# A change to a kernel

A Trainium2 kernel in Tile. Each change is traced through the code before it is run; then its result is given, and at the end why.

## The inputs

From the reference program:

~~~python
D_MODEL = 2048
BATCH = 1
SEQ = 512
DEPTH = 1
MIX_WIDTH = D_MODEL
ATTN_WIDTH = MIX_WIDTH // 2
LRU_WIDTH = MIX_WIDTH - ATTN_WIDTH
HEAD_DIM = 64
N_Q_HEADS = ATTN_WIDTH // HEAD_DIM
N_KV_HEADS = 4
Q_PER_KV = N_Q_HEADS // N_KV_HEADS
WINDOW = 128
BLOCK = 128
ROPE_THETA = 10000.0
LRU_BLOCK = 64
N_LRU_BLOCKS = LRU_WIDTH // LRU_BLOCK
CONV_WIDTH = 4
CONV_PAD_LEFT = 2
CONV_PAD_RIGHT = CONV_WIDTH - 1 - CONV_PAD_LEFT
LRU_C = 8.0
PEER_HEADS = 8
PEER_QDIM = 256
PEER_HALF = PEER_QDIM // 2
N_KEYS = 128
N_EXPERTS = N_KEYS * N_KEYS
PEER_TOPK = 16
PEER_CHUNK = 128
EPS = 1e-6
NEG = -1e30
Q_COLS = N_Q_HEADS * HEAD_DIM
KV_COLS = N_KV_HEADS * HEAD_DIM
IN_COLS = Q_COLS + 2 * KV_COLS + 2 * LRU_WIDTH
kernel_name = "hymba_swa_rglru_peer_encoder"
~~~

The reference program's inputs, by name, type and shape:

~~~text
x: float32 [1, 512, 2048]
g_mix: float32 [1, 2048]
w_in: float32 [1, 2048, 3584]
sink: float32 [1, 16]
conv_w: float32 [1, 4, 1024]
conv_b: float32 [1, 1024]
fwd_wa: float32 [1, 16, 64, 64]
fwd_ba: float32 [1, 1024]
fwd_wx: float32 [1, 16, 64, 64]
fwd_bx: float32 [1, 1024]
fwd_lam: float32 [1, 1024]
bwd_wa: float32 [1, 16, 64, 64]
bwd_ba: float32 [1, 1024]
bwd_wx: float32 [1, 16, 64, 64]
bwd_bx: float32 [1, 1024]
bwd_lam: float32 [1, 1024]
g_attn_out: float32 [1, 1024]
g_lru_out: float32 [1, 1024]
w_out: float32 [1, 2048, 2048]
g_ffn: float32 [1, 2048]
w_pq: float32 [1, 2048, 2048]
sub_k1: float32 [1, 8, 128, 128]
sub_k2: float32 [1, 8, 128, 128]
u_emb: float32 [1, 16384, 2048]
v_emb: float32 [1, 16384, 2048]
g_final: float32 [2048]
~~~

## The kernel

This version passes the check below. Parts that the changes do not touch are left out, as marked.

~~~python
from contextlib import ExitStack
import numpy as np
import concourse.bass as bass
import concourse.tile as tile
from concourse import mybir
from concourse._compat import with_exitstack
F32 = mybir.dt.float32
F32R = mybir.dt.float32r
I32 = mybir.dt.int32
U32 = mybir.dt.uint32
AF = mybir.ActivationFunctionType
ALU = mybir.AluOpType
AX = mybir.AxisListType
PSUM = bass.MemoryType.PSUM
DRAM = bass.MemoryType.DRAM
S = 512
D = 2048
KD = D // 128
NT = S // 128
EPS = 1e-6
NEG = -1e30
# ... lines 22 to 24 left out
NH = 8
TOPK = 16
NSLOT = NH * TOPK
NBLK = 128
GRP = 4
NG = NBLK // GRP
DT = 3
DW = DT * 128
TB = 32
NTB = DW // TB
C_GMIX = 0
# ... lines 36 to 41 left out
C_GB = 112
# ... lines 43 to 67 left out
):
    nc = tc.nc
    V, A, P, T = nc.vector, nc.scalar, nc.gpsimd, nc.tensor
    def pool(name, bufs=1, side="left", **kw):
        es = ExitStack()
        p = es.enter_context(tc.tile_pool(name=name, bufs=bufs, side=side, reuse_waits="tile", **kw))
        ctx.callback(es.close)
        return p, es.close
    ctx.enter_context(tc.manual_schedule())
    const, _ = pool("const")
    rawp, _ = pool("raw", bufs=2)
    hip, _ = pool("hi", bufs=2)
    lop, _ = pool("lo", bufs=2)
    stat, _ = pool("stat", bufs=2)
    psA = ctx.enter_context(tc.tile_pool(name="psA", bufs=4, space=PSUM))
    psB = ctx.enter_context(tc.tile_pool(name="psB", bufs=2, space=PSUM))
    psC = ctx.enter_context(tc.tile_pool(name="psC", bufs=2, space=PSUM))
    dram = ctx.enter_context(tc.tile_pool(name="dram", bufs=1, space=DRAM))
    gd = dram.tile([128, NTB, NBLK, TB], F32, name="gd")
    id_sb = const.tile([128, 128], F32, name="id_sb")
    io_sb = const.tile([128, 128], F32, name="io_sb")
    eps_sb = const.tile([128, 1], F32, name="eps_sb")
    cols_sb = const.tile([128, NCOL], F32, name="cols_sb")
    def col(c):
        return cols_sb[:, c:c + 1]
    srcs = []
    for ct in range(8):
# ... lines 95 to 97 left out
        for kq in range(4):
            srcs.append((w2[c, kq], "p k c -> p (k c)"))
    for half in (1, 0):
        for c in range(4):
            for kq in range(2):
                srcs.append((w_out[c, 2 * half + kq], "p k c -> p (k c)"))
    for c in range(4):
        for kq in range(4):
            srcs.append((w_pq[c, kq], "p k c -> p (k c)"))
    vv = v_emb.rearrange("(g j e) (c n) -> g c e j n", j=GRP, e=128, n=512)
    def usrc(g):
# ... lines 109 to 120 stand in the diff
        raw = rawp.tile([128, D], F32, tag="raw", name="raw")
        if how == "v":
            nc.sync.dma_start(out=raw.rearrange("p (j n) -> p j n", j=GRP), in_=src)
        elif how is None:
# ... lines 125 to 141 stand in the diff
    def mm3(ps, ah, al, bh, bl, first, last):
        T.matmul(ps, ah, bh, start=first, stop=False)
        T.matmul(ps, ah, bl, start=False, stop=False)
        T.matmul(ps, al, bh, start=False, stop=last)
    def rstd_of(ssq, n, w=1):
        r = stat.tile([128, w], F32, tag=f"rstd{w}", name="rstd")
        A.activation(out=r, in_=ssq, func=AF.Sqrt, scale=1.0 / n, bias=eps_sb)
        V.reciprocal(out=r, in_=r)
# ... lines 150 to 168 stand in the diff
    V.memset(xrp, 0.0)
    for g in gwt:
        V.memset(g, 0.0)
    def load_gw(ct):
        t = gwt[ct % 2]
# ... lines 174 to 198 stand in the diff
    lam = cols_sb[:, C_LAM:C_LAM + 16]
    nl = lru2.tile([128, 16], F32, name="nl")
    sg = lru2.tile([128, 16], F32, name="sg")
    t1 = lru2.tile([128, 16], F32, name="t1")
    t2 = lru2.tile([128, 16], F32, name="t2")
    V.tensor_scalar(out=nl, in0=lam, scalar1=-1.0, scalar2=None, op0=ALU.mult)
    V.tensor_tensor(sg, lam, nl, op=ALU.min)
    A.activation(out=sg, in_=sg, func=AF.Sigmoid)
    V.tensor_scalar(out=t1, in0=sg, scalar1=-1.0, scalar2=2.0, op0=ALU.mult, op1=ALU.add)
    V.reciprocal(out=t1, in_=t1)
    V.tensor_tensor(t1, t1, sg, op=ALU.mult)
    V.tensor_tensor(t2, t1, t1, op=ALU.mult)
    V.tensor_scalar(out=sp4, in0=t2, scalar1=1.0 / 17, scalar2=None, op0=ALU.mult)
    for n in (15, 13, 11, 9, 7, 5, 3):
        V.scalar_tensor_tensor(out=sp4, in0=sp4, scalar=1.0 / n, in1=t2, op0=ALU.add, op1=ALU.mult)
    V.scalar_tensor_tensor(out=sp4, in0=sp4, scalar=1.0, in1=t1, op0=ALU.add, op1=ALU.mult)
    V.tensor_scalar(out=nl, in0=nl, scalar1=0.0, scalar2=None, op0=ALU.max)
    V.scalar_tensor_tensor(out=sp4, in0=sp4, scalar=2.0, in1=nl, op0=ALU.mult, op1=ALU.add)
    V.tensor_scalar(out=sp4, in0=sp4, scalar1=4.0, scalar2=None, op0=ALU.mult)
    def proj_cm():
        hi, lo = take()
        ps = psB.tile([128, S], F32, tag="B", name="ps_cm")
        for k in range(KD):
# ... lines 222 to 285 stand in the diff
            else:
# ... lines 287 to 335 stand in the diff
    P.dma_start(out=sink_sb, in_=sink.to_broadcast([128, NQ]))
    def do_rope(src, nh, tt, dst):
        def bc(i):
            return rope_sb[:, i, tt, :].unsqueeze(1).to_broadcast([128, nh, 32])
        s4 = src.rearrange("p (h two d) -> p h two d", two=2, d=32)
        x1, x2 = s4[:, :, 0, :], s4[:, :, 1, :]
        a = rop.tile([128, nh, 32], F32, tag="ra", name="ra")
        b = rop.tile([128, nh, 32], F32, tag="rb", name="rb")
        V.tensor_tensor(a, x1, bc(0), op=ALU.mult)
        P.tensor_tensor(b, x2, bc(1), op=ALU.mult)
        V.tensor_tensor(dst[:, :, 0:32], a, b, op=ALU.subtract)
        a2 = rop.tile([128, nh, 32], F32, tag="ra", name="ra2")
        b2 = rop.tile([128, nh, 32], F32, tag="rb", name="rb2_")
        V.tensor_tensor(a2, x2, bc(0), op=ALU.mult)
        P.tensor_tensor(b2, x1, bc(1), op=ALU.mult)
        V.tensor_tensor(dst[:, :, 32:64], a2, b2, op=ALU.add)
    def transposes(src, n, dst):
        pt = psC.tile([128, 512], F32, tag="C", name="pt")
# ... lines 354 to 357 left out
        s = rop.tile([128, 512], F32, tag="st", name="st_k", bufs=4)
        A.activation(out=s[:, 0:256], in_=ps[:, 0:256], func=AF.Copy, scale=rstd[:, tt:tt + 1])
        A.activation(out=vt[:, tt, :], in_=ps[:, 256:512], func=AF.Copy, scale=rstd[:, tt:tt + 1])
# ... lines 361 to 367 left out
        s = rop.tile([128, 512], F32, tag="st", name="st_q", bufs=4)
        A.activation(out=s, in_=ps, func=AF.Copy, scale=rstd8[:, tt:tt + 1])
# ... lines 370 to 375 left out
    _, ps = next(gen)
    todo = [k_evac(tt, ps[tt]) for tt in range(NT)]
    for c in (0, 1):
        gen = piece(4, xsl(xh), xsl(xl))
        late = []
        for kq, ps in gen:
# ... lines 382 to 388 left out
        todo = [q_evac(c, tt, ps[tt]) for tt in range(NT)]
# ... lines 390 to 393 left out
    x2p, _ = pool("x2")
    yta, yta_close = pool("yta")
    att, att_close = pool("att", bufs=2, side="right")
    att1, att1_close = pool("att1", bufs=1, side="right")
    x2 = x2p.tile([128, NT, D], F32, name="x2")
    yah = yta.tile([128, 8, S], F32R, name="yah")
# ... lines 400 to 425 stand in the diff
        V.tensor_tensor(es, skv, m, op=ALU.subtract)
        V.tensor_scalar(out=m, in0=m, scalar1=-1.0, scalar2=None, op0=ALU.mult)
        A.activation(out=es, in_=es, func=AF.Exp)
        for hh in range(2):
            A.activation(out=s[:, hh, 0:nk], in_=s[:, hh, 0:nk], func=AF.Exp, bias=m[:, hh:hh + 1],
                         accum_out=den[:, hh:hh + 1])
        V.tensor_tensor(den, den, es, op=ALU.add)
        V.reciprocal(out=den, in_=den)
        return n, pr, s, den, k0, nk
    def att_pv(n, pr, s, den, k0, nk):
        nb = nk // 128
        pts = []
        for hh in range(2):
            pt = psC.tile([128, 512], F32, tag="C", name="pt_att")
            for b in range(nb):
                T.transpose(pt[:, b * 128:(b + 1) * 128], s[:, hh, b * 128:(b + 1) * 128], id_sb)
            p = att.tile([128, 384], F32, tag=f"p{hh}", name=f"p{hh}")
            A.copy(p[:, 0:nk], pt[:, 0:nk])
            pts.append(p)
        ps = psB.tile([128, 512], F32, tag="B", name="ps_o")
        kv = pr // 2
        for hh in range(2):
            for b in range(nb):
                T.matmul(ps[:, hh * 64:hh * 64 + 64], pts[hh][:, b * 128:(b + 1) * 128],
                         vt[:, k0 + b, kv * 64:kv * 64 + 64], start=(b == 0), stop=(b == nb - 1))
        if pr == 0:
            y_cur[n] = att1.tile([128, 8, 2, HD], F32, tag="ya", name="y_att")
        V.tensor_tensor(y_cur[n][:, pr], ps[:, 0:128].rearrange("p (a b) -> p a b", a=2),
# ... lines 454 to 464 stand in the diff
                T.transpose(pt[:, j * 128:(j + 1) * 128], y[:, (4 * q + j) * 128:(4 * q + j + 1) * 128], id_sb)
            for j in range(4):
                k = 4 * q + j
                pj = pt[:, j * 128:(j + 1) * 128]
                d = slice(n * 128, (n + 1) * 128)
                A.activation(out=yah[:, k, d], in_=pj, func=AF.Copy, scale=col(C_GA + k))
# ... lines 471 to 493 stand in the diff
        ps = [psA.tile([128, 512], F32, tag="A", name=f"ps_l{tt}") for tt in range(NT)]
        for kq in range(2):
            hi, lo = take()
            for kk in range(4):
                k = 4 * kq + kk
                cc = slice(kk * 512, (kk + 1) * 512)
                for tt in range(NT):
# ... lines 501 to 509 stand in the diff
    ytl_close()
    xnp, _ = pool("xn", side="right")
# ... lines 512 to 542 stand in the diff
                T.transpose(pt[:, j * 128:(j + 1) * 128], xn[:, (4 * q + j) * 128:(4 * q + j + 1) * 128], id_sb)
            if tt == 0:
                hd, ld = H0[:, 4 * q:4 * q + 4, :], L0[:, 4 * q:4 * q + 4, :]
            else:
                d = slice((tt - 1) * 128, tt * 128)
                hd, ld = H1[:, 4 * q:4 * q + 4, d], L1[:, 4 * q:4 * q + 4, d]
# ... lines 549 to 555 stand in the diff
    P.dma_start(out=sk_sb, in_=sk)
    io16 = io_sb[:, 0:16].unsqueeze(1).to_broadcast([128, 32, 16])
    def route_pe(c, tt, q):
        qt = rt1.tile([128, 4, 128], F32, tag="qt", name="qt")
        transposes(q, 4, qt)
        ps = psB.tile([128, 512], F32, tag="B", name="ps_sc")
        for j in range(4):
            T.matmul(ps[:, j * 128:(j + 1) * 128], qt[:, j, :], sk_sb[:, 4 * c + j, :], start=True, stop=True)
        sc = rt2.tile([128, 4, 128], F32, tag="sc", name="sc")
        A.copy(sc.rearrange("p a b -> p (a b)"), ps)
        return sc
    def top16(src, val, ind):
        V.max(out=val[:, 0:8], in_=src)
        V.max_index(out=ind[:, 0:8], in_max=val[:, 0:8], in_values=src)
# ... lines 570 to 576 stand in the diff
        for j in range(4):
            top16(sc[:, j, :], tv[:, j, :], ti[:, j, :])
        V.tensor_copy(tf, ti)
        cand = rt1.tile([128, 2, 256], F32, tag="cand", name="cand")
        v4 = tv.rearrange("p (h s) k -> p h s k", s=2)
        for h in range(2):
            V.tensor_tensor(cand[:, h, :].rearrange("p (a b) -> p a b", a=16),
                            v4[:, h, 0, :].unsqueeze(2).to_broadcast([128, 16, 16]),
                            v4[:, h, 1, :].unsqueeze(1).to_broadcast([128, 16, 16]), op=ALU.add)
        pos = rt2.tile([128, 2, 16], U32, tag="pos", name="pos")
        h0 = 2 * c * 16
        for h in range(2):
            top16(cand[:, h, :], gts[:, tt, h0 + 16 * h:h0 + 16 * h + 16], pos[:, h, :])
        pa = rt2.tile([128, 2, 32], U32, tag="pa", name="pa")
        pf = rt2.tile([128, 2, 32], F32, tag="pf", name="pf")
        pos2 = pos.rearrange("p a b -> p (a b)")
# ... lines 593 to 627 stand in the diff
        V.tensor_reduce(out=sm, in_=g3, op=ALU.max, axis=AX.X)
        V.tensor_tensor(g3, g3, sm.unsqueeze(2).to_broadcast([128, NH, TOPK]), op=ALU.subtract)
        A.activation(out=gts[:, tt, :], in_=gts[:, tt, :], func=AF.Exp)
# ... lines 631 to 637 stand in the diff
    V.scalar_tensor_tensor(out=ef, in0=i1f[:, 0, :], scalar=128.0, in1=i2f[:, 0, :], op0=ALU.mult, op1=ALU.add)
    V.tensor_copy(idx, ef)
    rt2_close()
    rt1_close()
# ... lines 642 to 648 stand in the diff
        pt = psC.tile([128, 512], F32, tag="C", name="pt_l")
        for j, src in enumerate((i1f, i2f, gts)):
            T.transpose(pt[:, j * 128:(j + 1) * 128], src[:, tt, :], id_sb)
        A.copy(lt.rearrange("p a b -> p (a b)"), pt[:, 0:384])
        return lt
    def g_tokens():
        for tt in range(1, NT):
            lt = g_lists(tt)
            for tb in range(128 // TB):
# ... lines 658 to 702 stand in the diff
    def gather_gen():
        a_t, w_t = {}, {}
        def u_step(h, k):
            s = h * TOPK + k
            if k == 0:
                a_t[h] = sml.tile([128, TOPK], F32, tag="act", name="act")
            g = gat.tile([128, D], F32, tag="gat", name="gu")
            P.indirect_dma_start(out=g, out_offset=None, in_=u_emb,
                                 in_offset=bass.IndirectOffsetOnAxis(ap=idx[:, s:s + 1], axis=0))
            V.scalar_tensor_tensor(out=g, in0=g, scalar=1.0, in1=xn0, op0=ALU.mult, op1=ALU.mult,
                                   accum_out=a_t[h][:, k:k + 1])
# ... lines 714 to 720 left out
            g = gat.tile([128, D], F32, tag="gat", name="gv")
# ... lines 722 to 736 left out
    def load_g(g):
        t = wp.tile([128, NTB, GRP, TB], F32, tag="G", name="G", bufs=1)
        nc.sync.dma_start(out=t, in_=gd[:, :, g * GRP:(g + 1) * GRP, :])
        return t
    def weigh(b, G, Wh, Wl):
        j = b % GRP
        ga = acts.pop(b)
        V.tensor_tensor(ga.rearrange("p (a t) -> p a t", t=TB), ga.rearrange("p (a t) -> p a t", t=TB),
                        G[:, :, j, :], op=ALU.mult)
        A.copy(Wh[:, j, :], ga)
        V.tensor_tensor(Wl[:, j, :], ga, Wh[:, j, :].bitcast(F32), op=ALU.subtract)
    def new_w():
        Wh = wp.tile([128, GRP, DW], F32R, tag="Wh", name="Wh")
        Wl = wp.tile([128, GRP, DW], F32R, tag="Wl", name="Wl")
        return Wh, Wl
    def v_unit(c, W):
        Wh, Wl = W
        hi, lo = take()
        ps = []
        for tt in range(DT):
            if tt < 2:
                ps.append(psA.tile([128, 512], F32, tag="A", name="ps_v"))
            else:
                ps.append(psC.tile([128, 512], F32, tag="C", name="ps_v2"))
        for j in range(GRP):
            cc = slice(j * 512, (j + 1) * 512)
            for tt in range(DT):
                d = slice(tt * 128, (tt + 1) * 128)
                mm3(ps[tt], Wh[:, j, d], Wl[:, j, d], hi[:, cc], lo[:, cc], j == 0, j == GRP - 1)
        return ps
    def v_add(c, ps):
        for tt in range(DT):
            d = x2[:, tt + 1, c * 512:(c + 1) * 512]
# ... lines 770 to 811 stand in the diff
    x = np.ascontiguousarray(a["x"][0])
    w_in = a["w_in"][0]
    r = {}
    r["x"] = x
    r["xt"] = x.T.reshape(4, 4, 128, S).transpose(0, 2, 1, 3)
    def cm(v):
        return v.reshape(-1, 128).T
# ... lines 819 to 822 left out
    ], axis=1)
# ... lines 824 to 839 left out
    r["v_emb"] = a["v_emb"][0]
    r["g_ffn"] = a["g_ffn"].reshape(1, D)
    r["g_final"] = a["g_final"].reshape(1, D)
    r["ident"] = np.eye(128, dtype=f)
    r["iota"] = np.broadcast_to(np.arange(128, dtype=f), (128, 128))
    inv = np.power(10000.0, (-np.arange(32, dtype=f) / f(32)).astype(np.float64)).astype(f)
# ... lines 846 to 852 stand in the diff
_OUTS = [((S, D), "float32")]
def kernel(**inputs):
    import concourse.bacc as _bacc
    from concourse.bass_utils import run_bass_kernel_spmd as _run
    nc = _bacc.Bacc("TRN2", target_bir_lowering=False, num_devices=1)
    arrays, args = {}, []
    lay = _layout(inputs)
    for name in _INS:
        a = lay[name]
        arrays[f"in_{name}_dram"] = a
        args.append(nc.dram_tensor(f"in_{name}_dram", a.shape, mybir.dt.from_np(a.dtype), kind="ExternalInput").ap())
    for i, (shape, dtype) in enumerate(_OUTS):
        dt = mybir.dt.from_np(np.dtype(dtype))
        args.append(nc.dram_tensor(f"out_{i}_dram", shape, dt, kind="ExternalOutput").ap())
# ... lines 867 to 870 left out
~~~

## The check

Each version is built for the chip and then run in the instruction-level simulator with its race detector on. The run must end, and the outputs must be finite and agree with the reference within bounds. A version can fail by a data race, a semaphore race, a deadlock, NaN or inf, wrong values, a read of memory that it has not written, or a refusal by the build. The simulator fills memory that was never written with NaN and refuses most reads of bytes that still belong to an earlier tile. Tile gives a tile its slot at its first write; tiles of one tag take their slots in the order in which the code first writes them, while other ready work may be reordered; a deadlock over slots is found when the kernel is built.

## Change 1, to the kernel above

~~~diff
--- before.py
+++ after.py
@@ -109,12 +109,13 @@
         return [(u_t[g * GRP + j], None) for j in range(GRP)]
     def vsrc(g):
         return [(vv[g, c], "v") for c in range(4)]
-    srcs += usrc(0)
+    srcs += usrc(0) + usrc(1)
     for g in range(NG):
-        if g + 1 < NG:
-            srcs += usrc(g + 1)
         srcs += vsrc(g)
-    st = {"next": 0, "split": 0}
+        if g + 2 < NG:
+            srcs += usrc(g + 2)
+    N1 = 16
+    st = {"next": 0, "split": 0, "n3": N1, "xp": None}
     parts = {}
     def split(i):
         src, how = srcs[i]
@@ -125,17 +126,18 @@
             nc.sync.dma_start(out=raw, in_=src)
         else:
             nc.sync.dma_start(out=raw, in_=src.rearrange(how))
-        hi = hip.tile([128, D], F32R, tag="hi", name="hi")
-        lo = lop.tile([128, D], F32R, tag="lo", name="lo")
+        extra = i < st["n3"] and i % 3 == 2
+        hi = (st["xp"] if extra else hip).tile([128, D], F32R, tag="hi", name="hi")
+        lo = (st["xp"] if extra else lop).tile([128, D], F32R, tag="lo", name="lo")
         A.copy(hi, raw)
         V.tensor_tensor(lo, raw, hi.bitcast(F32), op=ALU.subtract)
         parts[i] = (hi, lo)
-    def ahead(n=2):
+    def ahead(n):
         while st["split"] < min(st["next"] + n, len(srcs)):
             split(st["split"])
             st["split"] += 1
-    def take():
-        ahead(2)
+    def take(n=2):
+        ahead(3 if st["next"] + 2 < st["n3"] else n)
         i = st["next"]
         st["next"] += 1
         return parts.pop(i)
@@ -150,19 +152,32 @@
         return r
     xgp, xg_close = pool("xg")
     ytl, ytl_close = pool("ytl", side="right")
+    hx, hx_close = pool("hx", side="right")
+    st["xp"] = hx
     lru1, lru1_close = pool("lru1", side="right")
     lru2, lru2_close = pool("lru2", bufs=1, side="right")
     xh = xgp.tile([128, KD, S], F32R, name="xh")
     xl = xgp.tile([128, KD, S], F32R, name="xl")
     ylh = ytl.tile([128, 8, S], F32R, name="ylh")
     yll = ytl.tile([128, 8, S], F32R, name="yll")
-    y_lru = lru1.tile([128, 8, S], F32, name="y_lru")
     rbc = lru1.tile([128, S], F32, name="rbc")
     ones = lru1.tile([128, 128], F32, name="ones")
     sp4 = lru1.tile([128, 16], F32, name="sp4")
     gwt = [lru1.tile([128, 4, 128], F32, name=f"gwt{i}") for i in range(2)]
     xrp = lru1.tile([128, S + 3], F32, name="xrp")
     nc.sync.dma_start(out=cols_sb, in_=cols)
+    ahead(1)
+    for u in range(4):
+        raw = rawp.tile([128, D], F32, tag="raw", name="raw")
+        nc.sync.dma_start(out=raw, in_=xt[u].rearrange("p k t -> p (k t)"))
+        for kk in range(4):
+            k = 4 * u + kk
+            r = raw[:, kk * S:(kk + 1) * S]
+            A.activation(out=xh[:, k, :], in_=r, func=AF.Copy, scale=col(C_GMIX + k))
+            V.scalar_tensor_tensor(out=xl[:, k, :], in0=r, scalar=col(C_GMIX + k),
+                                   in1=xh[:, k, :].bitcast(F32), op0=ALU.mult, op1=ALU.subtract)
+        if u == 2:
+            ahead(2)
     P.dma_start(out=id_sb, in_=ident)
     V.memset(eps_sb, EPS)
     V.memset(ones, 1.0)
@@ -174,25 +189,17 @@
         P.dma_start(out=t[0:64, :, 0:64], in_=gw[ct, 0:64])
         P.dma_start(out=t[64:128, :, 64:128], in_=gw[ct, 64:128])
     load_gw(0)
-    for u in range(4):
-        raw = rawp.tile([128, D], F32, tag="raw", name="raw")
-        nc.sync.dma_start(out=raw, in_=xt[u].rearrange("p k t -> p (k t)"))
-        for kk in range(4):
-            k = 4 * u + kk
-            r = raw[:, kk * S:(kk + 1) * S]
-            A.activation(out=xh[:, k, :], in_=r, func=AF.Copy, scale=col(C_GMIX + k))
-            V.scalar_tensor_tensor(out=xl[:, k, :], in0=r, scalar=col(C_GMIX + k),
-                                   in1=xh[:, k, :].bitcast(F32), op0=ALU.mult, op1=ALU.subtract)
-        if u == 0:
-            ahead(1)
     ssq = stat.tile([128, NT], F32, name="ssq")
     for tt in range(NT):
-        raw = rawp.tile([128, D], F32, tag="raw", name="raw")
-        nc.sync.dma_start(out=raw, in_=x[tt * 128:(tt + 1) * 128, :])
-        A.activation(out=raw, in_=raw, func=AF.Square, accum_out=ssq[:, tt:tt + 1])
+        xs = lru2.tile([128, D], F32, tag="xs", name="xs")
+        nc.sync.dma_start(out=xs, in_=x[tt * 128:(tt + 1) * 128, :])
+        A.activation(out=xs, in_=xs, func=AF.Square, accum_out=ssq[:, tt:tt + 1])
+    ahead(3)
     r4 = rstd_of(ssq, D, NT)
     rstd = const.tile([128, NT], F32, name="rstd")
     rstd8 = const.tile([128, NT], F32, name="rstd8")
+    rstdb = const.tile([128, NT], F32, name="rstdb")
+    rstda = const.tile([128, NT], F32, name="rstda")
     V.tensor_copy(rstd, r4)
     V.tensor_scalar(out=rstd8, in0=r4, scalar1=HD ** -0.5, scalar2=None, op0=ALU.mult)
     P.dma_start(out=io_sb, in_=iota)
@@ -222,64 +229,58 @@
             c = slice(k * 128, (k + 1) * 128)
             mm3(ps, hi[:, c], lo[:, c], xh[:, k, :], xl[:, k, :], k == 0, k == KD - 1)
         return ps
-    ps_y = [None]
-    def y_ssq(ct, ysq):
-        if ct == 0:
-            ps_y[0] = psC.tile([128, S], F32, tag="C", name="ps_y")
-        T.matmul(ps_y[0], ones, ysq, start=(ct == 0), stop=(ct == 7))
-    pend = []
-    for ct in range(8):
-        ps_r = proj_cm()
-        if ct == 0:
-            ps_rb = psC.tile([128, S], F32, tag="C", name="ps_rb")
-            for tt in range(NT):
-                rb = lru2.tile([128, 128], F32, tag="rb", name="rb")
-                V.tensor_scalar(out=rb, in0=ones, scalar1=rstd[:, tt:tt + 1], scalar2=None, op0=ALU.mult)
-                T.matmul(ps_rb[:, tt * 128:(tt + 1) * 128], rb, id_sb, start=True, stop=True)
-            V.tensor_copy(rbc, ps_rb)
-        if ct + 1 < 8:
-            load_gw(ct + 1)
-        V.tensor_tensor(xrp[:, 2:2 + S], ps_r, rbc, op=ALU.mult)
-        cv = lru2.tile([128, S], F32, tag="cv", name="cv")
+    ps_y = psC.tile([128, NT], F32, tag="C", name="ps_y")
+    cvs, gls, gpss, seqs = {}, {}, {}, {}
+    def lru_conv(ct, ps):
+        V.tensor_tensor(xrp[:, 2:2 + S], ps, rbc, op=ALU.mult)
+        cv = lru2.tile([128, S], F32, tag="cv", name="cv", bufs=2)
         V.tensor_scalar(out=cv, in0=xrp[:, 0:S], scalar1=col(C_CW + ct), scalar2=col(C_CB + ct),
                         op0=ALU.mult, op1=ALU.add)
         for j in range(1, 4):
             V.scalar_tensor_tensor(out=cv, in0=xrp[:, j:j + S], scalar=col(C_CW + 8 * j + ct),
                                    in1=cv, op0=ALU.mult, op1=ALU.add)
-        ps_g = proj_cm()
-        gl = lru2.tile([128, S], F32, tag="gl", name="gl")
-        V.tensor_tensor(gl, ps_g, rbc, op=ALU.mult)
+        cvs[ct] = cv
+    def lru_gates(ct):
         gps = []
         for g in range(4):
             p = psA.tile([128, S], F32, tag="A", name=f"ps_gate{g}")
-            T.matmul(p, gwt[ct % 2][:, g, :], cv, start=True, stop=True)
+            T.matmul(p, gwt[ct % 2][:, g, :], cvs[ct], start=True, stop=True)
             gps.append(p)
-        for f in pend:
-            y_ssq(*f)
-        pend = []
-        hs = []
+        gpss[ct] = gps
+        if ct + 2 < 8:
+            load_gw(ct + 2)
+    def lru_act(ct):
+        gps = gpss.pop(ct)
         rt, it, sq = [], [], []
         for d in range(2):
             r = lru2.tile([128, S], F32, tag=f"r{d}", name=f"r{d}")
             i = lru2.tile([128, S], F32, tag=f"i{d}", name=f"i{d}")
             A.activation(out=r, in_=gps[2 * d], func=AF.Sigmoid, bias=col(C_BA + 8 * d + ct))
             A.activation(out=i, in_=gps[2 * d + 1], func=AF.Sigmoid, bias=col(C_BX + 8 * d + ct))
-            A.activation(out=r, in_=r, func=AF.Tanh, scale=sp4[:, 8 * d + ct:8 * d + ct + 1])
             rt.append(r)
             it.append(i)
+        for d in range(2):
+            r = rt[d]
+            A.activation(out=r, in_=r, func=AF.Tanh, scale=sp4[:, 8 * d + ct:8 * d + ct + 1])
         for d in range(2):
             s = lru2.tile([128, S], F32, tag=f"s{d}", name=f"s{d}")
             A.activation(out=s, in_=rt[d], func=AF.Sqrt)
             sq.append(s)
-        A.activation(out=gl, in_=gl, func=AF.Gelu_apprx_tanh)
+        A.activation(out=gls[ct], in_=gls[ct], func=AF.Gelu_apprx_tanh)
+        seqs[ct] = (rt, it, sq)
+    def lru_scan(ct):
+        rt, it, sq = seqs.pop(ct)
+        cv, gl = cvs.pop(ct), gls.pop(ct)
+        hs = []
+        for d in range(2):
+            P.tensor_tensor(it[d], it[d], cv, op=ALU.mult)
         for d in range(2):
             r, i, s = rt[d], it[d], sq[d]
-            P.tensor_tensor(i, i, cv, op=ALU.mult)
             V.tensor_scalar(out=r, in0=r, scalar1=1.0, scalar2=None, op0=ALU.add)
             V.reciprocal(out=r, in_=r)
             V.scalar_tensor_tensor(out=s, in0=s, scalar=2.0, in1=r, op0=ALU.mult, op1=ALU.mult)
+            V.tensor_scalar(out=r, in0=r, scalar1=2.0, scalar2=-1.0, op0=ALU.mult, op1=ALU.add)
             V.tensor_tensor(s, s, i, op=ALU.mult)
-            V.tensor_scalar(out=r, in0=r, scalar1=2.0, scalar2=-1.0, op0=ALU.mult, op1=ALU.add)
             h = lru2.tile([128, S], F32, tag=f"h{d}", name=f"h{d}")
             if d == 0:
                 V.tensor_tensor_scan(out=h, data0=r, data1=s, initial=0.0, op0=ALU.mult, op1=ALU.add)
@@ -287,49 +288,82 @@
                 V.tensor_tensor_scan(out=h[:, ::-1], data0=r[:, ::-1], data1=s[:, ::-1], initial=0.0,
                                      op0=ALU.mult, op1=ALU.add)
             hs.append(h)
-        y = y_lru[:, ct, :]
-        V.tensor_tensor(y, hs[0], hs[1], op=ALU.add)
+        y = hs[0]
+        V.tensor_tensor(y, y, hs[1], op=ALU.add)
         V.tensor_tensor(y, y, gl, op=ALU.mult)
         ysq = lru2.tile([128, S], F32, tag="ysq", name="ysq")
         P.tensor_tensor(ysq, y, y, op=ALU.mult)
-        pend.append((ct, ysq))
-    def piece(c_units, lh, ll):
+        A.activation(out=ylh[:, ct, :], in_=y, func=AF.Copy, scale=col(C_GB + ct))
+        V.scalar_tensor_tensor(out=yll[:, ct, :], in0=y, scalar=col(C_GB + ct),
+                               in1=ylh[:, ct, :].bitcast(F32), op0=ALU.mult, op1=ALU.subtract)
+        return ysq
+    def y_ssq(ct, ysq):
+        for tt in range(NT):
+            T.matmul(ps_y[:, tt:tt + 1], ysq[:, tt * 128:(tt + 1) * 128], ones[:, 0:1],
+                     start=(ct == 0 and tt == 0), stop=(ct == 7 and tt == NT - 1))
+    pend = []
+    for ct in range(8):
+        ps_r = proj_cm()
+        if ct == 0:
+            load_gw(1)
+            ps_rb = psC.tile([128, S], F32, tag="C", name="ps_rb")
+            for tt in range(NT):
+                rb = lru2.tile([128, 128], F32, tag="rb", name="rb")
+                V.tensor_scalar(out=rb, in0=ones, scalar1=rstd[:, tt:tt + 1], scalar2=None, op0=ALU.mult)
+                T.matmul(ps_rb[:, tt * 128:(tt + 1) * 128], rb, id_sb, start=True, stop=True)
+            V.tensor_copy(rbc, ps_rb)
+        else:
+            lru_gates(ct - 1)
+            lru_act(ct - 1)
+        lru_conv(ct, ps_r)
+        ps_g = proj_cm()
+        for f in pend:
+            y_ssq(*f)
+        pend = []
+        gl = lru2.tile([128, S], F32, tag="gl", name="gl", bufs=2)
+        V.tensor_tensor(gl, ps_g, rbc, op=ALU.mult)
+        gls[ct] = gl
+        if ct > 0:
+            pend.append((ct - 1, lru_scan(ct - 1)))
+    def piece(c_units, lh, ll, outer=None):
         ps = [psA.tile([128, 512], F32, tag="A", name=f"ps_p{tt}") for tt in range(NT)]
         nk = 4 * c_units
         for kq in range(c_units):
             hi, lo = take()
-            for kk in range(4):
+            todo = [(kk, tt) for kk in range(4) for tt in range(NT)]
+            if kq == 0 and outer:
+                todo = [(kk, tt) for tt in outer for kk in range(4)]
+            for kk, tt in todo:
                 k = 4 * kq + kk
                 c = slice(kk * 512, (kk + 1) * 512)
-                for tt in range(NT):
-                    mm3(ps[tt], lh(k, tt), ll(k, tt), hi[:, c], lo[:, c], k == 0, k == nk - 1)
+                mm3(ps[tt], lh(k, tt), ll(k, tt), hi[:, c], lo[:, c], k == 0, k == nk - 1)
             yield kq, ps
     def xsl(t):
         return lambda k, tt: t[:, k, tt * 128:(tt + 1) * 128]
     gen = piece(4, xsl(xh), xsl(xl))
+    lru_gates(7)
+    lru_act(7)
     next(gen)
     for f in pend:
         y_ssq(*f)
-    rb2 = lru1.tile([128, S], F32, name="rb2")
-    A.activation(out=rb2, in_=ps_y[0], func=AF.Sqrt, scale=1.0 / 1024, bias=eps_sb)
-    V.reciprocal(out=rb2, in_=rb2)
-    for ct in range(8):
-        y = y_lru[:, ct, :]
-        V.scalar_tensor_tensor(out=y, in0=y, scalar=col(C_GB + ct), in1=rb2, op0=ALU.mult, op1=ALU.mult)
-        A.copy(ylh[:, ct, :], y)
-        V.tensor_tensor(yll[:, ct, :], y, ylh[:, ct, :].bitcast(F32), op=ALU.subtract)
-        if ct == 3:
-            next(gen)
+    ysq7 = lru_scan(7)
     next(gen)
+    y_ssq(7, ysq7)
+    next(gen)
+    ssqb = stat.tile([128, NT], F32, name="ssqb")
+    V.tensor_copy(ssqb, ps_y)
+    rb4 = rstd_of(ssqb, 1024, NT)
+    V.tensor_copy(rstdb, rb4)
     lru2_close()
     lru1_close()
+    hx_close()
     qkp, qk_close = pool("qk", side="right")
     rop, rop_close = pool("rop", bufs=2, side="right")
     qT = qkp.tile([128, 8, S], F32, name="qT")
     kT = qkp.tile([128, NKV, S], F32, name="kT")
     vt = qkp.tile([128, NT, NKV * HD], F32, name="vt")
     rope_sb = qkp.tile([128, 2, NT, 32], F32, name="rope_sb")
-    mask_sb = qkp.tile([128, 2, 128], F32, name="mask_sb")
+    mask_sb = qkp.tile([128, 384], F32, name="mask_sb")
     sink_sb = qkp.tile([128, NQ], F32, name="sink_sb")
     P.dma_start(out=rope_sb, in_=rope)
     P.dma_start(out=mask_sb, in_=mask)
@@ -400,26 +434,21 @@
     yal = yta.tile([128, 8, S], F32R, name="yal")
     P.dma_start(out=x2, in_=x.rearrange("(t p) d -> p t d", p=128))
     y_cur = {}
+    ssqa = stat.tile([128, NT], F32, name="ssqa")
     def att_scores(n, pr):
         k0, k1 = max(n - 1, 0), min(n + 1, NT - 1)
         nk = (k1 - k0 + 1) * 128
-        s = att.tile([128, 2, 384], F32, tag="s", name="s_att", bufs=3)
+        s = att.tile([128, 2, 384], F32, tag="s", name="s_att", bufs=4)
         for hh in range(2):
             ps = psB.tile([128, 512], F32, tag="B", name="ps_s")
             pl = slice(hh * 64, hh * 64 + 64)
             T.matmul(ps[:, 0:nk], qT[pl, pr, n * 128:(n + 1) * 128],
                      kT[pl, pr // 2, k0 * 128:k0 * 128 + nk], start=True, stop=True)
-            o = 0
-            for kb in range(k0, k1 + 1):
-                if kb == n:
-                    V.tensor_copy(s[:, hh, o:o + 128], ps[:, o:o + 128])
-                else:
-                    V.tensor_tensor(s[:, hh, o:o + 128], ps[:, o:o + 128], mask_sb[:, 0 if kb < n else 1, :],
-                                    op=ALU.add)
-                o += 128
-        m = att.tile([128, 2], F32, tag="m", name="m_att")
-        den = att.tile([128, 2], F32, tag="den", name="den")
-        es = att.tile([128, 2], F32, tag="es", name="es")
+            mo = (k0 - n + 1) * 128
+            V.tensor_tensor(s[:, hh, 0:nk], ps[:, 0:nk], mask_sb[:, mo:mo + nk], op=ALU.add)
+        m = att.tile([128, 2], F32, tag="m", name="m_att", bufs=4)
+        den = att.tile([128, 2], F32, tag="den", name="den", bufs=4)
+        es = att.tile([128, 2], F32, tag="es", name="es", bufs=4)
         skv = sink_sb[:, 2 * pr:2 * pr + 2]
         V.tensor_reduce(out=m, in_=s[:, :, 0:nk], op=ALU.max, axis=AX.X)
         V.tensor_tensor(m, m, skv, op=ALU.max)
@@ -454,11 +483,8 @@
                         den.unsqueeze(2).to_broadcast([128, 2, HD]), op=ALU.mult)
     def att_out(n):
         y = y_cur.pop(n).rearrange("p a b c -> p (a b c)")
-        sq = att1.tile([128, 1], F32, tag="sq", name="sq")
         jk = att1.tile([128, 1024], F32, tag="jk", name="jk")
-        A.activation(out=jk, in_=y, func=AF.Square, accum_out=sq)
-        r = rstd_of(sq, 1024)
-        V.tensor_scalar(out=y, in0=y, scalar1=r, scalar2=None, op0=ALU.mult)
+        A.activation(out=jk, in_=y, func=AF.Square, accum_out=ssqa[:, n:n + 1])
         for q in range(2):
             pt = psC.tile([128, 512], F32, tag="C", name="pt_y")
             for j in range(4):
@@ -471,23 +497,24 @@
                 V.scalar_tensor_tensor(out=yal[:, k, d], in0=pj, scalar=col(C_GA + k),
                                        in1=yah[:, k, d].bitcast(F32), op0=ALU.mult, op1=ALU.subtract)
     def att_gen():
-        prev = None
+        prev = []
         for n in range(NT):
             for pr in range(8):
-                cur = att_scores(n, pr)
+                prev.append(att_scores(n, pr))
                 yield
-                if prev is not None:
-                    att_pv(*prev)
-                    if prev[1] == 7:
-                        att_out(prev[0])
-                prev = cur
-        yield
-        att_pv(*prev)
-        att_out(prev[0])
-    def add_piece(c, ps):
+                if len(prev) > 2:
+                    f = prev.pop(0)
+                    att_pv(*f)
+                    if f[1] == 7:
+                        att_out(f[0])
+        for f in prev:
+            yield
+            att_pv(*f)
+        att_out(NT - 1)
+    def add_piece(c, ps, r):
         for tt in range(NT):
             d = x2[:, tt, c * 512:(c + 1) * 512]
-            V.tensor_tensor(d, ps[tt], d, op=ALU.add)
+            V.scalar_tensor_tensor(out=d, in0=ps[tt], scalar=r[:, tt:tt + 1], in1=d, op0=ALU.mult, op1=ALU.add)
     ag = att_gen()
     next(ag)
     for c in range(4):
@@ -501,9 +528,11 @@
                     d = slice(tt * 128, (tt + 1) * 128)
                     mm3(ps[tt], ylh[:, k, d], yll[:, k, d], hi[:, cc], lo[:, cc], k == 0, k == 7)
                 next(ag, None)
-        add_piece(c, ps)
+        add_piece(c, ps, rstdb)
     for _ in ag:
         pass
+    ra4 = rstd_of(ssqa, 1024, NT)
+    V.tensor_copy(rstda, ra4)
     att1_close()
     att_close()
     qk_close()
@@ -512,31 +541,26 @@
     H1 = xnp.tile([128, KD, DW], F32R, name="H1")
     L1 = xnp.tile([128, KD, DW], F32R, name="L1")
     xn0 = xnp.tile([128, D], F32, name="xn0")
-    for c in range(4):
-        for kq, ps in piece(2, xsl(yah), xsl(yal)):
-            pass
-        add_piece(c, ps)
-    yta_close()
-    lst, _ = pool("lst")
-    h0p, h0_close = pool("h0")
-    tmp, tmp_close = pool("tmp")
-    idx = lst.tile([128, NSLOT], I32, name="idx")
-    gate0 = lst.tile([128, NSLOT], F32, name="gate0")
-    i1f = lst.tile([128, NT, NSLOT], F32, name="i1f")
-    i2f = lst.tile([128, NT, NSLOT], F32, name="i2f")
-    gts = lst.tile([128, NT, NSLOT], F32, name="gts")
-    H0 = h0p.tile([128, KD, 128], F32R, name="H0")
-    L0 = h0p.tile([128, KD, 128], F32R, name="L0")
-    gbc = tmp.tile([128, D], F32, name="gbc")
+    uap, _ = pool("ua", bufs=GRP, side="right")
+    gbp, gb_close = pool("gb", side="right")
+    gbc = gbp.tile([128, D], F32, name="gbc")
     P.dma_start(out=gbc, in_=g_ffn.to_broadcast([128, D]))
-    def xh_of(t0, t1):
-        return lambda k, tt: t0[:, k, :] if tt == 0 else t1[:, k, (tt - 1) * 128:tt * 128]
-    for tt in range(NT):
-        xn = xn0 if tt == 0 else tmp.tile([128, D], F32, tag="xn", name="xn")
+    sq4 = gbp.tile([128, NT, 4], F32, name="sq4")
+    jk4 = gbp.tile([128, 512], F32, name="jk4")
+    def sq_piece(c, tt):
+        A.activation(out=jk4, in_=x2[:, tt, c * 512:(c + 1) * 512], func=AF.Square, accum_out=sq4[:, tt, c:c + 1])
+    def add_tile(c, tt, p, r):
+        d = x2[:, tt, c * 512:(c + 1) * 512]
+        V.scalar_tensor_tensor(out=d, in0=p, scalar=r[:, tt:tt + 1], in1=d, op0=ALU.mult, op1=ALU.add)
+        sq_piece(c, tt)
+    def norm_tile(tt):
+        xn = xn0 if tt == 0 else gbp.tile([128, D], F32, tag="xn", name="xn")
         sq = stat.tile([128, 1], F32, tag="sqx", name="sqx")
-        A.activation(out=xn, in_=x2[:, tt, :], func=AF.Square, accum_out=sq)
+        V.tensor_reduce(out=sq, in_=sq4[:, tt, :], op=ALU.add, axis=AX.X)
         r = rstd_of(sq, D)
         V.scalar_tensor_tensor(out=xn, in0=x2[:, tt, :], scalar=r, in1=gbc, op0=ALU.mult, op1=ALU.mult)
+        return xn
+    def xnt_tile(tt, xn):
         for q in range(4):
             pt = psC.tile([128, 512], F32, tag="C", name="pt_x")
             for j in range(4):
@@ -549,7 +573,41 @@
             p3 = pt.rearrange("p (j t) -> p j t", j=4)
             A.copy(hd, p3)
             V.tensor_tensor(ld, p3, hd.bitcast(F32), op=ALU.subtract)
-    tmp_close()
+    for c in range(3):
+        for kq, ps in piece(2, xsl(yah), xsl(yal)):
+            pass
+        for tt in range(NT):
+            add_tile(c, tt, ps[tt], rstda)
+    un = [take(), take(1)]
+    order = (1, 2, 3, 0)
+    done = []
+    for tt in order:
+        p = psA.tile([128, 512], F32, tag="A", name=f"ps_z{tt}")
+        d = slice(tt * 128, (tt + 1) * 128)
+        for k in range(8):
+            hi, lo = un[k // 4]
+            cc = slice((k % 4) * 512, (k % 4 + 1) * 512)
+            mm3(p, yah[:, k, d], yal[:, k, d], hi[:, cc], lo[:, cc], k == 0, k == 7)
+        add_tile(3, tt, p, rstda)
+        done.append((tt, norm_tile(tt)))
+        if len(done) > 1:
+            xnt_tile(*done.pop(0))
+    yta_close()
+    lst, _ = pool("lst")
+    ga1p, _ = pool("ga1", bufs=GRP)
+    lst2, lst2_close = pool("lst2")
+    h0p, h0_close = pool("h0")
+    idx = lst.tile([128, NSLOT], I32, name="idx")
+    gate0 = lst.tile([128, NSLOT], F32, name="gate0")
+    i1f = lst2.tile([128, NT, NSLOT], F32, name="i1f")
+    i2f = lst2.tile([128, NT, NSLOT], F32, name="i2f")
+    gts = lst2.tile([128, NT, NSLOT], F32, name="gts")
+    H0 = h0p.tile([128, KD, 128], F32R, name="H0")
+    L0 = h0p.tile([128, KD, 128], F32R, name="L0")
+    xnt_tile(*done.pop(0))
+    gb_close()
+    def xh_of(t0, t1):
+        return lambda k, tt: t0[:, k, :] if tt == 0 else t1[:, k, (tt - 1) * 128:tt * 128]
     rt1, rt1_close = pool("rt1")
     rt2, rt2_close = pool("rt2", bufs=2)
     sk_sb = rt1.tile([128, 16, 128], F32, name="sk_sb")
@@ -570,7 +628,13 @@
         V.match_replace(out=src, in_to_replace=val[:, 0:8], in_values=src, imm_value=-3.0e38)
         V.max(out=val[:, 8:16], in_=src)
         V.max_index(out=ind[:, 8:16], in_max=val[:, 8:16], in_values=src)
+    late_red = []
+    def flush_red():
+        for d, eq in late_red:
+            V.tensor_reduce(out=d, in_=eq, op=ALU.add, axis=AX.X)
+        late_red.clear()
     def route_dve(c, tt, sc):
+        eqs = []
         tv = rt2.tile([128, 4, 16], F32, tag="tv", name="tv")
         ti = rt2.tile([128, 4, 16], U32, tag="ti", name="ti")
         tf = rt2.tile([128, 4, 16], F32, tag="tf", name="tf")
@@ -593,35 +657,34 @@
         V.tensor_scalar(out=pa[:, 0, :], in0=pos2, scalar1=4, scalar2=None, op0=ALU.logical_shift_right)
         V.tensor_scalar(out=pa[:, 1, :], in0=pos2, scalar1=15, scalar2=None, op0=ALU.bitwise_and)
         V.tensor_copy(pf, pa)
+        flush_red()
         for s, dst in ((0, i1f), (1, i2f)):
-            eq = rt1.tile([128, 32, 16], F32, tag="eq", name="eq")
-            V.tensor_tensor(eq, pf[:, s, :].unsqueeze(2).to_broadcast([128, 32, 16]), io16, op=ALU.is_equal)
+            eq = rt1.tile([128, 32, 16], F32, tag=f"eq{s}", name="eq")
+            P.tensor_tensor(eq, pf[:, s, :].unsqueeze(2).to_broadcast([128, 32, 16]), io16, op=ALU.subtract)
+            V.tensor_scalar(out=eq, in0=eq, scalar1=0.0, scalar2=None, op0=ALU.is_equal)
             for h in range(2):
-                V.tensor_tensor(eq[:, 16 * h:16 * h + 16, :], eq[:, 16 * h:16 * h + 16, :],
+                P.tensor_tensor(eq[:, 16 * h:16 * h + 16, :], eq[:, 16 * h:16 * h + 16, :],
                                 tf[:, 2 * h + s, :].unsqueeze(1).to_broadcast([128, 16, 16]), op=ALU.mult)
-            V.tensor_reduce(out=dst[:, tt, h0:h0 + 32], in_=eq, op=ALU.add, axis=AX.X)
+            eqs.append((dst[:, tt, h0:h0 + 32], eq))
+        return eqs
     queue = []
     def route_step():
         if queue:
-            c, tt, q = queue.pop(0)
-            sc = route_pe(c, tt, q)
-            route_dve(c, tt, sc)
+            f = queue.pop(0)
+            sc = route_pe(*f)
+            late_red.extend(route_dve(f[0], f[1], sc))
     for c in range(4):
-        for kq, ps in piece(4, xh_of(H0, H1), xh_of(L0, L1)):
+        for kq, ps in piece(4, xh_of(H0, H1), xh_of(L0, L1), order if c == 0 else None):
             if kq < 3:
                 route_step()
-        last = queue.pop(0) if queue else None
         qs = []
         for tt in range(NT):
-            if tt == 3 and last is not None:
-                sc = route_pe(*last)
-                route_dve(last[0], last[1], sc)
+            if tt == 3:
+                route_step()
             q = rt1.tile([128, 512], F32, tag=f"q{tt}", name=f"q{tt}")
             A.copy(q, ps[tt])
             qs.append((c, tt, q))
         queue += qs
-    while queue:
-        route_step()
     def softmax_gates(tt):
         g3 = gts[:, tt, :].rearrange("p (h k) -> p h k", h=NH)
         sm = stat.tile([128, NH], F32, tag="sm", name="sm")
@@ -631,7 +694,25 @@
         V.tensor_reduce(out=sm, in_=g3, op=ALU.add, axis=AX.X)
         V.reciprocal(out=sm, in_=sm)
         V.tensor_tensor(g3, g3, sm.unsqueeze(2).to_broadcast([128, NH, TOPK]), op=ALU.mult)
-    for tt in range(NT):
+    def u_block(b):
+        hi, lo = take()
+        ps = psB.tile([128, 512], F32, tag="B", name="ps_u")
+        for k in range(KD):
+            c = slice(k * 128, (k + 1) * 128)
+            mm3(ps[:, 0:DW], hi[:, c], lo[:, c], H1[:, k, :], L1[:, k, :], k == 0, k == KD - 1)
+        return ps
+    acts = {}
+    def gelu_block(b, ps):
+        p = ga1p if b // GRP == 1 else uap
+        ga = p.tile([128, DW], F32, tag="ga", name="ga")
+        A.activation(out=ga, in_=ps[:, 0:DW], func=AF.Gelu_apprx_tanh)
+        acts[b] = ga
+    for j in range(GRP):
+        ps = u_block(j)
+        route_step()
+        gelu_block(j, ps)
+    flush_red()
+    for tt in (1, 2, 3, 0):
         softmax_gates(tt)
     V.tensor_copy(gate0, gts[:, 0, :])
     ef = rt1.tile([128, NSLOT], F32, name="ef")
@@ -642,7 +723,6 @@
     h0_close()
     gsp, gs_close = pool("gst", bufs=1)
     oh, oh_close = pool("oh", bufs=2)
-    uap, _ = pool("ua", bufs=1, side="right")
     NB = 8
     def g_lists(tt):
         lt = oh.tile([128, 3, 128], F32, tag="lt", name="lt")
@@ -658,45 +738,34 @@
                 stg = gsp.tile([128, NBLK, TB], F32, tag="stg", name="stg")
                 for t0 in range(0, TB, NB):
                     ta = tb * TB + t0
-                    B = oh.tile([128, NB, 128], F32, tag="B", name="ohB")
+                    B = oh.tile([128, NB, 128], F32, tag="B", name="ohB", bufs=3)
                     P.tensor_tensor(B, io_sb.unsqueeze(1).to_broadcast([128, NB, 128]),
                                     lt[:, 1, ta:ta + NB].unsqueeze(2).to_broadcast([128, NB, 128]),
                                     op=ALU.subtract)
                     V.tensor_scalar(out=B, in0=B, scalar1=0.0, scalar2=None, op0=ALU.is_equal)
                     for tq in range(0, NB, 4):
                         ps = psC.tile([128, 4, 128], F32, tag="C", name="ps_G")
+                        Ao = oh.tile([128, 4, 128], F32, tag="A", name="ohA", bufs=3)
                         for t in range(4):
                             tk = ta + tq + t
-                            Ao = oh.tile([128, 128], F32, tag="A", name="ohA", bufs=4)
-                            V.tensor_scalar(out=Ao, in0=io_sb, scalar1=lt[:, 0, tk:tk + 1],
+                            V.tensor_scalar(out=Ao[:, t, :], in0=io_sb, scalar1=lt[:, 0, tk:tk + 1],
                                             scalar2=lt[:, 2, tk:tk + 1], op0=ALU.is_equal, op1=ALU.mult)
-                            T.matmul(ps[:, t, :], B[:, tq + t, :], Ao, start=True, stop=True)
+                            T.matmul(ps[:, t, :], B[:, tq + t, :], Ao[:, t, :], start=True, stop=True)
                         A.copy(stg[:, :, t0 + tq:t0 + tq + 4], ps.rearrange("p t i -> p i t"))
                     yield
                 nc.sync.dma_start(out=gd[:, (tt - 1) * (128 // TB) + tb], in_=stg)
-    acts = {}
-    def u_block(b):
-        hi, lo = take()
-        ps = psB.tile([128, 512], F32, tag="B", name="ps_u")
-        for k in range(KD):
-            c = slice(k * 128, (k + 1) * 128)
-            mm3(ps[:, 0:DW], hi[:, c], lo[:, c], H1[:, k, :], L1[:, k, :], k == 0, k == KD - 1)
-        return ps
-    def gelu_block(b, ps):
-        ga = uap.tile([128, DW], F32, tag="ga", name="ga", bufs=GRP)
-        A.activation(out=ga, in_=ps[:, 0:DW], func=AF.Gelu_apprx_tanh)
-        acts[b] = ga
     gt_gen = g_tokens()
     nstep = DW // NB
     for j in range(GRP):
         for _ in range(nstep // GRP):
             next(gt_gen, None)
-        ps = u_block(j)
-        gelu_block(j, ps)
+        ps = u_block(GRP + j)
+        gelu_block(GRP + j, ps)
     for _ in gt_gen:
         pass
     oh_close()
     gs_close()
+    lst2_close()
     wp, w_close = pool("w", bufs=2)
     gat, gat_close = pool("gat", bufs=3, side="right")
     sml, sml_close = pool("sml", bufs=2)
@@ -770,42 +839,42 @@
             V.tensor_tensor(d, ps[tt], d, op=ALU.add)
     def tick():
         next(gg, None)
-    G = load_g(0)
-    Wc = new_w()
-    for j in range(GRP):
-        weigh(j, G, *Wc)
+    Ws = {}
+    def weigh_group(g):
+        G = load_g(g)
+        Ws[g] = new_w()
+        for j in range(GRP):
+            weigh(g * GRP + j, G, *Ws[g])
+    weigh_group(0)
+    weigh_group(1)
     for g in range(NG):
-        Wn = None
-        if g + 1 < NG:
-            G = load_g(g + 1)
-            Wn = new_w()
+        W = Ws.pop(g)
+        n2 = g + 2 < NG
+        for c in range(4):
+            ps = v_unit(c, W)
+            v_add(c, ps)
+            tick()
+            if c == 1 and n2:
+                G = load_g(g + 2)
+        if n2:
+            Ws[g + 2] = new_w()
             for j in range(GRP):
-                b = (g + 1) * GRP + j
+                b = (g + 2) * GRP + j
                 ps = u_block(b)
                 gelu_block(b, ps)
-                weigh(b, G, *Wn)
+                weigh(b, G, *Ws[g + 2])
                 tick()
-        for c in range(4):
-            ps = v_unit(c, Wc)
-            v_add(c, ps)
-            tick()
-        Wc = Wn
     for _ in gg:
         pass
-    sml_close()
-    gat_close()
-    w_close()
-    fin, fin_close = pool("fin", bufs=2)
-    gf = fin.tile([128, D], F32, tag="gf", name="gf", bufs=1)
+    gf = rawp.tile([128, D], F32, tag="raw", name="gf")
     P.dma_start(out=gf, in_=g_final.to_broadcast([128, D]))
-    for tt in (1, 2, 3, 0):
-        o = fin.tile([128, D], F32, tag="o", name="o")
+    for tt in (0, 1, 2, 3):
+        o = gat.tile([128, D], F32, tag="gat", name="o")
         sq = stat.tile([128, 1], F32, tag="sqx", name="sqf")
         A.activation(out=o, in_=x2[:, tt, :], func=AF.Square, accum_out=sq)
         r = rstd_of(sq, D)
         V.scalar_tensor_tensor(out=o, in0=x2[:, tt, :], scalar=r, in1=gf, op0=ALU.mult, op1=ALU.mult)
         nc.sync.dma_start(out=out[tt * 128:(tt + 1) * 128, :], in_=o)
-    fin_close()
 def _layout(inp):
     f = np.float32
     a = {k: np.asarray(v) for k, v in inp.items()}
@@ -846,7 +915,8 @@
     ang = np.arange(S, dtype=f)[:, None] * inv[None, :]
     r["rope"] = np.stack([np.cos(ang), np.sin(ang)]).astype(f).reshape(2, NT, 128, 32).transpose(2, 0, 1, 3)
     i, j = np.arange(128)[:, None], np.arange(128)[None, :]
-    r["mask"] = np.stack([np.where(j >= i, 0.0, NEG), np.where(j <= i, 0.0, NEG)], axis=1).astype(f)
+    r["mask"] = np.concatenate([np.where(j >= i, 0.0, NEG), np.zeros((128, 128)), np.where(j <= i, 0.0, NEG)],
+                               axis=1).astype(f)
     return {k: np.ascontiguousarray(v) for k, v in r.items()}
 _INS = ["x", "xt", "cols", "w1", "w2", "gw", "sink", "w_out", "w_pq", "sk", "u_t", "u_emb", "v_emb",
         "g_ffn", "g_final", "ident", "iota", "rope", "mask"]
~~~

### Trace

1. The hunks, in order.
- `srcs` order becomes u0, u1, then v(g), u(g+2). `st` gains `n3` and `xp`. `split` sends every third early unit to pool `hx`. `take(n)` looks ahead 3, then n.
- New pool `hx` (right) and tile `xs`; `y_lru` is removed; the x^T load moves up; `rstdb` and `rstda` are added.
- The LRU is skewed by one `ct`. `ps_y` becomes [128, 4], and the LRU norm scale moves into `add_piece`.
- The mask becomes 384 wide; attention runs two deep, with tags `s`, `m`, `den`, `es` at 4 buffers; `ssqa` is added.
- `uap` and `gbp` open on the right. `add_tile`, `norm_tile` and `xnt_tile` replace the norm loop; the last w_out piece runs per tile.
- Routing gains `late_red` and tags `eq0`/`eq1`. The first U blocks move up, and `ga1p` and `lst2` are added.
- One-hot tile `Ao` is widened, weighing runs two groups ahead, and the tail reuses `raw` and `gat`.

2. Unit order. U blocks 0-3, then 4-7, are consumed before the main loop. The loop then takes v(g) and u(g+2). The list is u0, u1, v0, u2, v1, u3, which matches; at g = 30 and 31 both sides stop adding u.

3. Can the lookahead of 3 outrun the slots? Units 0 and 1 use `hi`, 2 uses `hx`, 3 and 4 use `hi`, 5 uses `hx`. At next = 1, unit 3 needs unit 0's slot, whose matmuls are already written. At next = 3, unit 5 needs unit 2's slot, also consumed. At next = 13 the split reaches 15; at 14 the test 16 < 16 is false, so nothing is split; at 15 unit 16 takes the slot of 13. Unit 14 is read at ct = 7, before `hx_close()`. No cycle.

4. Space in the LRU phase. If `NCOL` is 120 (last printed column 112 plus 8): const about 1664; raw, hi and lo 49152; stat about 448; xg 65536; ytl 32768; hx 16384. `lru1` holds 2048 + 512 + 64 + 4096 + 2080 = 8800. `lru2` holds 256 + 8192 + 512 + 4096 + 4096 + 16384 + 2048 = 35584. The sum is 210336, against about 208 KiB, the usable figure the Trainium skill's SBUF page gives. It fits by about 2,500 bytes. The definition of `NCOL` is left out.

5. LRU skew. `cv` has 2 slots: `lru_conv(2)` takes the slot of cv 0, last read by `lru_scan(0)` in trip 1. `gl` behaves alike. `load_gw(ct + 2)` follows the gate matmuls on the same `gwt`. `ysq` has one slot: `y_ssq(*f)` comes before the next `lru_scan`, including 6 before 7. The four gate banks are read by `lru_act(7)` before `next(gen)` first writes `ps_p`, because the generator is lazy.

6. Does one start flag suffice for four columns of `ps_y`? `start=(ct == 0 and tt == 0)` clears the whole bank's bits, by the Trainium skill's PSUM page. Columns 1-3 then find clear bits and overwrite, and later `ct` values add. The product of `ysq[:, tokens]` transposed with `ones[:, 0:1]` is the per-token sum, matching `rstdb[:, tt]` as a scalar per token partition. Correct.

7. Mask: n = 0 gives mo = 128 and width 256 (zeros, right); n = 1 gives 0 and 384; n = 3 gives 0 and 256 (left, zeros). Right.

8. Attention. At most three score tiles are live against 4 slots. `att_out(n)` precedes the PV of (n+1, 0), which rewrites `ya`. The tail handles (3,6) and (3,7), then `att_out(3)`. `ssqa` is whole before `ra4`.

9. Last w_out piece. `un = [take(), take(1)]` holds both `hi` slots, and `take(1)` avoids splitting a third unit ahead of its matmuls. Without it, a later split would wait for matmuls that follow it.

10. The `xn` tile in that loop: how many are live? `gbp, gb_close = pool("gb", side="right")` takes the default `bufs=1`, and `gbp.tile([128, D], F32, tag="xn", name="xn")` names no other count, so there is one slot. `order = (1, 2, 3, 0)`.
- Trip tt = 1: `done.append((tt, norm_tile(tt)))` writes xn(1). `len(done) > 1` is false, so nothing reads it.
- Trip tt = 2: `norm_tile(2)` writes xn(2) before `xnt_tile(*done.pop(0))` runs for tile 1. Two tiles are live on one slot.

11. Does that wait close into a cycle? The VectorE write of xn(2) must wait for all sixteen transposes of xn(1). These go four per `pt_x`, in tag C with 2 slots. Groups q = 0 and 1 can run. Group q = 2 needs a slot released by `V.tensor_tensor(ld, p3, ...)` of q = 0. That VectorE instruction stands after the xn(2) write, and VectorE's queue is strict FIFO by the Trainium skill's TensorE page. VectorE waits for TensorE, which waits for VectorE.

12. Can reordering undo it? If the scheduler passes over the blocked write and first issues the transposes and evacuations of tile 1, the cycle is gone: those need nothing from xn(2). The kernel, however, enters `tc.manual_schedule()`, and its other reuses are written so that each slot's readers stand before its next writer, as in `route_step()` at `tt == 3`. If the written order stands per engine, the cycle is closed. What `manual_schedule` permits is not printed, so the finding is strong but not certain. Trip tt = 3 repeats the pattern; tt = 0 uses `xn0` and does not.

13. Routing. `flush_red()` reads the old `eq` tiles before they are rewritten. c = 1 to 3 each do three steps plus one at tt == 3; the last four go beside the U blocks, then a final flush. `i1f` and `i2f` are complete before `ef`.

14. Later phases. Blocks 0-3 sit in `uap`, 4-7 in `ga1p`; block 8 takes a `uap` slot that `weigh_group(0)` has read. `load_g(g + 2)` follows the weighing of g + 1. `Ws[g + 2]` reuses the slots of g after its V units. The left pools close in stack order: rt2, rt1, h0, oh, gst, lst2. The part of the gather code left out is not judged.

15. Weighing. The arithmetic, indices and space hold where printed. The one fault met is the single `xn` slot with two live tiles, which in written order makes VectorE and TensorE wait on each other; the build would find it. The remaining chance of passing rests on the scheduler moving tile 1's transposes ahead of the blocked write. The forecast is a deadlock.

Verdict before the run: it deadlocks (chance of passing: 36 in 100).

### Result

The version deadlocked.

~~~text
DeadlockException: Deadlock detected!
Tile raw_5012 (needed by I-5013, InstDMACopy from kernel.py::128) is waiting for a slot of tag 'raw' (without tag= or offset=, a tile's tag is its name) of pool 'raw' (bufs=2); all of that tag's slots are held by raw_4952, raw_4958.
Tile pt_x_4754 (needed by I-4755, InstMatmult from kernel.py::567) is waiting for a slot of tag 'C' of pool 'psC' (bufs=2); all of that tag's slots are held by pt_x_4740, pt_x_4747.
Tile xn_4733 (needed by I-4739, InstTensorScalarPtr from kernel.py::561) is waiting for a slot of tag 'xn' (without tag= or offset=, a tile's tag is its name) of pool 'gb' (bufs=1); all of that tag's slots are held by xn_4699.
If the tiles on a line above must be live at the same time, raise bufs= for their tag or give some of them another tag.
  line 937, in kernel: with tile.TileContext(nc) as tc:
~~~

## Trying a fix

Steps 10 and 11 found this fault: tag `xn` of pool `gb` has bufs=1, so xn_4733 waits for xn_4699, while pt_x_4754 waits for a psC slot held by pt_x_4740 and pt_x_4747; raw_5012 is a queue behind it. Two `xn` slots keep the overlap.

~~~diff
--- before.py
+++ after.py
@@ -555,5 +555,5 @@
         sq_piece(c, tt)
     def norm_tile(tt):
-        xn = xn0 if tt == 0 else gbp.tile([128, D], F32, tag="xn", name="xn")
+        xn = xn0 if tt == 0 else gbp.tile([128, D], F32, tag="xn", name="xn", bufs=2)
         sq = stat.tile([128, 1], F32, tag="sqx", name="sqx")
         V.tensor_reduce(out=sq, in_=sq4[:, tt, :], op=ALU.add, axis=AX.X)
~~~

With two slots xn(2) is written beside xn(1), and xn(3) comes after the transposes of xn(1), so VectorE no longer waits for later transposes. The slot costs 8192 bytes: with `yta` open the phase rises from about 198784 to 206976 of about 212,800, and the left pools opened after `yta_close()` need 29696 against its 32768. The remaining risk is a fault in left-out lines or in a later phase that the deadlock hid. Chance of passing: 84 in 100.

The patched version passed the check.

The run confirms that a second `xn` slot cures the fault and keeps the change's overlap, at 8192 more bytes per partition until `gb_close()`; the patched version was not run on a chip. The space totals rest on the assumed `NCOL` of 120, which the run does not measure. In "the left pools opened after `yta_close()` need 29696", the sum covers `lst`, `ga1`, `lst2` and `h0`; `rt1` and later ones open after `gb_close()`.

## Why change 1 failed

The deciding rule comes from the code and the message: with written order kept per engine, a write that waits for a slot deadlocks when the work that frees the slot needs, directly or through another slot, an instruction that stands behind that write on the same engine. Here the last transposes of xn(1) need a `psC` slot, and the VectorE instruction that frees it stands behind the write of xn(2).

In the kernel before the change, tag `xn` also had one slot, but each tile's transposes and evacuations followed its norm within the same trip, so the slot's readers stood before its next writer.

On a chip. The build stops while the instructions are being ordered, so no program exists and nothing reaches a chip.

The trace in hindsight. The forecast was right; steps 10 and 11 decided it.

Step 12 rested on a guess about what `tc.manual_schedule()` permits; the result settles that the scheduler did not move tile 1's evacuations ahead of the blocked write. Step 4 rested on an assumed `NCOL` of 120, its definition being left out, and step 14 left the omitted gather code unjudged. The patched version differs only in the slot count of `xn`, so the lookahead, LRU skew, routing and later phases pass the check as the change wrote them. The run showed no second fault.

To carry over. When a loop is skewed so that a tile is produced one trip before it is consumed, count the live tiles of its tag against `bufs`. Where they outnumber the slots, follow what the consumer of the old tile waits for: if that leads to an instruction behind the new tile's producer on the same engine, add a slot or write the consumer first.
